# A change to a kernel

A Trainium2 kernel in Tile for eight cores. Each change is traced through the code before it is run; then its result is given, and at the end why.

## The inputs

From the reference program:

~~~python
D_MODEL = 2048
BATCH = 1
SEQ = 512
DEPTH = 1
GRID_W = 64
ROPE_THETA = 10000.0
Q_BLOCK = 128
EPS = 1e-6
HEAD_DIM = 128
HA = 8
HKV = 2
G_A = HA // HKV
HB = 8
QK_NOPE = 128
QK_ROPE = 64
V_DIM = 128
KV_RANK = 512
QK_B = QK_NOPE + QK_ROPE
W_QA = HA * HEAD_DIM
W_KA = HKV * HEAD_DIM
W_VA = HKV * HEAD_DIM
W_QB = HB * QK_B
W_CKV = KV_RANK
W_KPE = QK_ROPE
W_IN = W_QA + W_KA + W_VA + W_QB + W_CKV + W_KPE
MIX_A = HA * HEAD_DIM
MIX_B = HB * V_DIM
MIX_W = MIX_A + MIX_B
D_FF = 4 * D_MODEL
N_MOD = 6
kernel_name = "hybrid_gqa_mla_axialrope_block"
_drawn_inputs = setup_float32
def setup_float32(seed: int = 0) -> dict:
    key = jax.random.key(0)
    ks = jax.random.split(key, 20)
    f = jnp.float32
    def w(k, shape, fan_in):
        return jax.random.normal(k, shape, f) * (fan_in ** -0.5)
    def gain(k, shape):
        return 1.0 + 0.05 * jax.random.normal(k, shape, f)
    L = DEPTH
    return {
        "x": jax.random.normal(ks[0], (BATCH, SEQ, D_MODEL), f),
        "c": jax.random.normal(ks[1], (BATCH, D_MODEL), f),
        "w_ada": w(ks[2], (L, D_MODEL, N_MOD * D_MODEL), D_MODEL),
        "b_ada": 0.02 * jax.random.normal(ks[3], (L, N_MOD * D_MODEL), f),
        "g_pre_attn": gain(ks[4], (L, D_MODEL)),
        "w_in": w(ks[5], (L, D_MODEL, W_IN), D_MODEL),
        "g_q_a": gain(ks[6], (L, HEAD_DIM)),
        "g_k_a": gain(ks[7], (L, HEAD_DIM)),
        "g_ckv": gain(ks[8], (L, KV_RANK)),
        "w_kv_b": w(ks[9], (L, KV_RANK, HB * (QK_NOPE + V_DIM)), KV_RANK),
        "g_out_a": gain(ks[10], (L, MIX_A)),
        "g_out_b": gain(ks[11], (L, MIX_B)),
        "w_out": w(ks[12], (L, MIX_W, D_MODEL), MIX_W),
        "g_post_attn": gain(ks[13], (L, D_MODEL)),
        "g_pre_mlp": gain(ks[14], (L, D_MODEL)),
        "w_mlp_in": w(ks[15], (L, D_MODEL, D_FF), D_MODEL),
        "w_mlp_out": w(ks[16], (L, D_FF, D_MODEL), D_FF),
        "g_post_mlp": gain(ks[17], (L, D_MODEL)),
    }
def setup_float32(seed=0):
    import zlib
    import numpy as np
    out = dict(_drawn_inputs(seed))
    spreads = {}
    factors = {'g_pre_attn': 7.518,
     'g_q_a': 8.0,
     'g_k_a': 8.0,
     'g_ckv': 3.505,
     'g_out_a': 3.224,
     'g_out_b': 3.352}
    for name, (base, spread) in spreads.items():
        noise = np.random.default_rng([zlib.crc32(name.encode()), seed]).standard_normal(out[name].shape)
        drawn = base * np.exp(spread * noise) if base else spread * noise
        out[name] = __import__('jax').numpy.asarray(drawn.astype(out[name].dtype))
    for name, factor in factors.items():
        out[name] = (out[name] * factor).astype(out[name].dtype)
    return out
def setup_inputs():
    return {k: jnp.asarray(v).astype(jnp.bfloat16) for k, v in setup_float32(0).items()}
~~~

## The kernel

This version passes the check below. Parts that the changes do not touch are left out, as marked.

~~~python
import numpy as np
import ml_dtypes
import concourse.bass as bass
from concourse import mybir
BF = mybir.dt.bfloat16
F32 = mybir.dt.float32
ALU = mybir.AluOpType
ACT = mybir.ActivationFunctionType
AX = mybir.AxisListType
RG = [list(range(8))]
ALL = ("core_a", "core_b", "hbm")
EPS = 1e-6
def input_shard_spec():
    return {
        "w_kv_b": (None, None, ALL),
        "w_mlp_in": (None, None, ALL),
        "w_mlp_out": (None, ALL, None),
    }
def _rope_np(dim):
    t = np.arange(512)
    row, col = (t // 64).astype(np.float32), (t % 64).astype(np.float32)
    half = dim // 2
    inv = np.float32(10000.0) ** (-np.arange(0, half, 2, dtype=np.float32) / np.float32(half))
    ar, ac = row[:, None] * inv, col[:, None] * inv
    ang = np.concatenate([ar, ar, ac, ac], axis=-1).astype(np.float32)
    def lay(a):
        return a.reshape(4, 128, dim).transpose(1, 0, 2).reshape(128, 4 * dim)
    return lay(np.cos(ang)).astype(np.float32), lay(np.sin(ang)).astype(np.float32)
def kernel(tc, ins, outs):
    nc = tc.nc
    V, S, G, T = nc.vector, nc.scalar, nc.gpsimd, nc.tensor
    out = outs[0]
    def gate(later, *earlier, sync=True):
        kind = mybir.DependencyClass.Sync if sync else mybir.DependencyClass.NoSync
        for e in earlier:
            tc.add_manual_dep(later.ins, e.ins.name, mybir.DependencyInfo(kind, mybir.DependencyReason.DATA), reason="pace")
    p = np.arange(128)
    ident = np.eye(128, dtype=np.float32)
    selY = np.zeros((128, 2, 32), np.float32)
    for t in range(2):
        for i in range(16):
            selY[np.arange(8) * 16 + i, t, t * 16 + i] = 1
    selX = np.zeros((8, 128, 2, 32), np.float32)
    for k in range(8):
# ... lines 45 to 53 left out
    d_cb = nc.inline_tensor(cb, name="c_bf")
    d_cf = nc.inline_tensor(cf, name="c_f32")
    d_tab = nc.inline_tensor(ctab, name="c_tab")
    d_sx = nc.inline_tensor(selX.reshape(1024, 64).astype(ml_dtypes.bfloat16), name="c_selx")
    pid = nc.sync.partition_id()
# ... lines 59 to 61 left out
    with es:
# ... lines 63 to 65 left out
        K = 1024
        def ov(shape, dt, name, kb):
            return ovp.tile(shape, dt, name=name, tag=name, offset=int(kb * K))
        def st(shape, dt=BF, name=None, tag=None, bufs=1):
            return sb.tile(shape, dt, name=name, tag=tag or name, bufs=bufs)
        def ps(name, shape, dt=F32, tag="acc"):
            return psp.tile(shape, dt, name=name, tag=tag, bufs={"acc": 4, "tp": 2, "sm": 2}[tag])
        def xchg(pairs, stream, **kw):
            with tc.collective(replica_groups=RG, shared_outs=[o[:] for o, _ in pairs], sems=len(pairs), stream=stream) as cc:
                incs = [cc.remote_dma_broadcast_einops(o[:], i, remote_sem=s, **kw) for (o, i), s in zip(pairs, cc.sems)]
                trig = list(cc.triggers)
                for (o, _), s, n in zip(pairs, cc.sems, incs):
                    cc.wait_inc(s, n, acquire=[o[:]])
            return trig
        nc.scalar.preload_act_table_set("natural_log_exp_and_others")
        ET = mybir.EngineType
        es.enter_context(tc.manual_schedule(engines={ET.PE, ET.Activation, ET.DVE, ET.Pool}))
        DS = nc.sync.dma_start
        ct = st([128, 16], BF, "ct")
        DS(out=ct[:], in_=ins["c"][0, :].rearrange("(p j) -> p j", j=16))
        consb = st([128, 192], BF, "consb")
        DS(out=consb[:, 0:128], in_=d_cb[:, 0:128])
        x = ov([128, 4, 2048], BF, "x", 0)
        xin = ins["x"][0].rearrange("(t p) d -> p t d", p=128)
        DS(out=x[:, 0, :], in_=xin[:, 0, :])
        consf = st([128, 129], F32, "consf")
        wa = ins["w_ada"][0].rearrange("(p j) n -> p j n", j=16)
        ada1 = [ov([128, 4, 512], BF, f"ada1_{k}", 64 + 4 * k) for k in range(4)]
        bsl = st([128, 6], BF, "bsl")
        ba = ins["b_ada"][0]
        for k in range(4):
            DS(out=ada1[k][:, :, 0:256], in_=wa[:, 4 * k:4 * k + 4, bass.ds(pid * 256, 256)])
            DS(out=ada1[k][:, :, 256:512], in_=wa[:, 4 * k:4 * k + 4, bass.ds(pid * 256 + 2048, 256)])
            if k == 0:
                DS(out=consf[:, 0:1], in_=d_cf[:, 0:1])
                DS(out=bsl[:, 0:2], in_=ba[bass.ds(pid * 256, 256)].rearrange("(j p) -> p j", p=128))
                DS(out=bsl[:, 2:4], in_=ba[bass.ds(pid * 256 + 2048, 256)].rearrange("(j p) -> p j", p=128))
                DS(out=bsl[:, 4:6], in_=ins["g_pre_attn"][0, bass.ds(pid * 256, 256)].rearrange("(j p) -> p j", p=128))
# ... lines 104 to 112 left out
        s16 = consf[:, 0:1]
        def rstd(o, ss, n, w):
            tmp = st([128, w], F32, "rstdtmp%d" % w, bufs=2)
            S.activation(tmp[:], ss, ACT.Ln, bias=eps[:, 0:1], scale=1.0 / n)
            S.activation(o, tmp[:], ACT.Exp, scale=-0.5)
# ... lines 118 to 131 left out
        crep = st([128, 16, 32], BF, "crep")
        V.tensor_copy(crep[:, :, 0:16], chi[:].unsqueeze(2).broadcast_to([128, 16, 16]))
        V.tensor_copy(crep[:, :, 16:32], clo[:].unsqueeze(2).broadcast_to([128, 16, 16]))
        def matvec(tiles, name):
            acc = ps("mv_" + name, [128, 512], tag="sm")
            for k in range(4):
                for q in range(4):
                    T.matmul(acc[32 * q:32 * q + 32, :], lhsT=crep[:, 4 * k + q, :], rhs=tiles[k][:, q, :],
                             start=(k == 0), stop=(k == 3))
            rows = ov([128, 512], F32, "mvrows" + name, {"b0": 29, "b1": 113}[name])
            V.tensor_copy(rows[:], acc[:])
            return rows
        n_ev = [0]
        def evac(o, i, scale=None, e=None):
            n_ev[0] += 1
            if e == "S" or (e is None and n_ev[0] % 2):
                if scale is None:
                    return S.copy(o, i)
                return S.activation(o, i, ACT.Copy, scale=scale)
            if scale is None:
                return V.tensor_copy(o, i)
            return V.tensor_scalar(o, i, scale, None, ALU.mult)
        xT = ov([128, 16, 512], BF, "xT", 16)
        ssx = st([128, 4], F32, "ssx")
        rx = st([128, 4], F32, "rx")
        junkx = ov([128, 2048], BF, "junkx", 32)
        junk = st([128, 512], BF, "junk")
        def xsq(t):
            S.activation(junkx[:], x[:, t, :], ACT.Square, accum_out=ssx[:, t:t + 1])
        def xtr(t, gs, e):
            for g in gs:
                tp = ps("xtp", [128, 4, 128], BF, tag="acc")
                for c in range(4):
                    T.transpose(tp[:, c, :], x[:, t, (4 * g + c) * 128:(4 * g + c + 1) * 128], identb)
                evac(xT[:, 4 * g:4 * g + 4, 128 * t:128 * t + 128], tp[:], e=e[g % len(e)])
# ... lines 167 to 185 left out
        V.tensor_copy(shbf[:].rearrange("p (r j) -> p r j", j=2), modall[:, :, 0:2])
        shrep = [shbf[:, c:c + 1].broadcast_to([128, 128]) for c in range(16)]
        W = ov([128, 16, 520], BF, "W", 96)
        wi = ins["w_in"][0].rearrange("(c p) n -> p c n", p=128)
        for k in range(2):
            cs = slice(8 * k, 8 * k + 8)
            for d in (DS(out=W[:, cs, 0:64], in_=wi[:, cs, bass.ds(pid * 64 + 1024, 64)]),
                      DS(out=W[:, cs, 64:128], in_=wi[:, cs, bass.ds(pid * 64 + 3072, 64)]),
                      DS(out=W[:, cs, 128:136], in_=wi[:, cs, bass.ds(pid * 8 + 3584, 8)])):
                gate(d, mpsw)
        gqk = st([128, 2, 128], BF, "gqk")
        DS(out=gqk[:, 0, :], in_=ins["g_q_a"][0, :].partition_broadcast(128))
        DS(out=gqk[:, 1, :], in_=ins["g_k_a"][0, :].partition_broadcast(128))
        selX_ = st([128, 2, 32], BF, "selX")
        DS(out=selX_[:].rearrange("p a b -> p (a b)"), in_=d_sx[bass.ds(pid * 128, 128), :])
        tab = ov([128, 1536], F32, "tab", 112.5)
        DS(out=tab[:], in_=d_tab[:, :])
        DS(out=W[:, :, 136:264], in_=wi[:, :, bass.ds(pid * 128, 128)])
        DS(out=W[:, :, 264:520], in_=wi[:, :, bass.ds(pid * 192 + 1536, 256)])
        gcolf = st([128, 2], F32, "gcolf")
        gckvf = st([128, 4], F32, "gckvf")
        for c in range(16):
            evac(xT[:, c, :], xT[:, c, :], modall[:, c // 2, 2 + c % 2:3 + c % 2], e="V")
        xsq(2)
        xsq(3)
        rstd(rx[:], ssx[:], 2048, 4)
        t_cA = tab[:, 0:512].rearrange("p (t d) -> p t d", t=4)
        t_sA = tab[:, 512:1024].rearrange("p (t d) -> p t d", t=4)
        t_cB = tab[:, 1024:1280].rearrange("p (t d) -> p t d", t=4)
        t_sB = tab[:, 1280:1536].rearrange("p (t d) -> p t d", t=4)
        gtab = [ov([128, 4, 128], F32, f"gtab{k}", 118.5 + 2 * k) for k in range(4)]
        for k in range(2):
            gb = gqk[:, k, :].unsqueeze(1).broadcast_to([128, 4, 128])
            V.tensor_tensor(gtab[2 * k][:], t_cA, gb, ALU.mult)
            V.tensor_tensor(gtab[2 * k + 1][:], t_sA, gb, ALU.mult)
        psS = [ps(f"psS{t}", [128, 136]) for t in range(4)]
        bps = ps("bps", [128, 136], tag="sm")
        for c in range(16):
            T.matmul(bps[:], lhsT=shrep[c], rhs=W[:, c, 0:136], start=(c == 0), stop=(c == 15))
# ... lines 225 to 229 left out
        for t in range(4):
            kvw = V.scalar_tensor_tensor(kvs[:, t, :], psS[t][:], rx[:, t:t + 1], bias[:, 0:136], ALU.mult, ALU.add)
        kvg = ov([128, 8, 4, 136], BF, "kvg", 134.5)
        kvtrig = xchg([(kvg, kvs[:])], None, repeat="R p t f -> S p R t f")
        def proj(c0, c1, nm, tag):
            bp = ps("b" + nm, [128, c1 - c0], tag="sm")
            for c in range(16):
                T.matmul(bp[:], lhsT=shrep[c], rhs=W[:, c, c0:c1], start=(c == 0), stop=(c == 15))
            S.copy(bias[:, c0:c1], bp[:])
            def run(t):
                acc = ps("p" + nm, [128, c1 - c0], tag=tag)
                for c in range(16):
                    T.matmul(acc[:], lhsT=xT[:, c, 128 * t:128 * t + 128], rhs=W[:, c, c0:c1], start=(c == 0), stop=(c == 15))
                return acc
            return run
        big = []
        def bulk(first=None, lag=3, **kw):
            d = DS(**kw)
            if first is not None:
                gate(d, first)
            if len(big) >= lag:
                gate(d, big[-lag])
            big.append(d)
            return d
        gcol = st([128, 2], BF, "gcol")
        gate(DS(out=gcol[:, 0:1], in_=ins["g_out_a"][0, bass.ds(pid * 128, 128)].unsqueeze(1)), kvtrig[0])
        gate(DS(out=gcol[:, 1:2], in_=ins["g_out_b"][0, bass.ds(pid * 128, 128)].unsqueeze(1)), kvtrig[0])
        gckv = st([128, 4], BF, "gckv")
        gate(DS(out=gckv[:], in_=ins["g_ckv"][0].rearrange("(j p) -> p j", p=128)), kvtrig[0])
        bcol = st([128, 4, 2], BF, "bcol")
        gcol3 = st([128, 3, 2], BF, "gcol3")
        for k, m in enumerate((2, 3, 4, 5)):
            gate(DS(out=bcol[:, k, :], in_=ba[bass.ds(pid * 256 + 2048 * m, 256)].rearrange("(j p) -> p j", p=128)), kvtrig[0])
        for k, nm in enumerate(("g_post_attn", "g_pre_mlp", "g_post_mlp")):
            gate(DS(out=gcol3[:, k, :], in_=ins[nm][0, bass.ds(pid * 256, 256)].rearrange("(j p) -> p j", p=128)), kvtrig[0])
        gate(DS(out=consb[:, 128:192], in_=d_cb[:, 128:192]), kvtrig[0])
        gate(DS(out=consf[:, 1:129], in_=d_cf[:, 1:129]), kvtrig[0])
        wkv = st([128, 4, 256], BF, "wkv")
        bulk(first=kvtrig[0], out=wkv[:], in_=ins["w_kv_b"][0].rearrange("(c p) n -> p c n", p=128))
        wo = ov([128, 2, 2048], BF, "wo", 126.5)
        for h in range(2):
            bulk(first=kvtrig[0], out=wo[:, h, :], in_=ins["w_out"][0, bass.ds(pid * 128 + 1024 * h, 128), :])
        ada2 = []
        for gcp in range(2):
            tiles = [ov([128, 4, 512], BF, f"ada2_{gcp}_{k}", 64 + 16 * gcp + 4 * k) for k in range(4)]
            for k in range(4):
                for mm in range(2):
                    off = 2048 * (2 + 2 * gcp + mm)
                    bulk(out=tiles[k][:, :, 256 * mm:256 * mm + 256], in_=wa[:, 4 * k:4 * k + 4, bass.ds(pid * 256 + off, 256)])
            ada2.append(tiles)
        W1 = [ov([128, 8, 1024], BF, "W1a", 32), ov([128, 8, 1024], BF, "W1b", 48)]
        w1in = ins["w_mlp_in"][0].rearrange("(c p) n -> p c n", p=128)
        for c in range(16):
            bulk(out=W1[c // 8][:, c % 8, :], in_=w1in[:, c, :], lag=4)
        def rope(o, src, ctab_, stab_, D, E, nm, rs=None):
            a = st([128, 4, D], F32, "ropeA%d" % D, bufs=1)
            b = st([128, 4, D], F32, "ropeB%d" % D, bufs=1)
            if rs is None:
                E.tensor_tensor(a[:], src, ctab_, ALU.mult)
                E.tensor_tensor(b[:], src, stab_, ALU.mult)
            else:
                for t in range(4):
                    E.scalar_tensor_tensor(a[:, t, :], src[:, t, :], rs[:, t:t + 1], ctab_[:, t, :], ALU.mult, ALU.mult)
                    E.scalar_tensor_tensor(b[:, t, :], src[:, t, :], rs[:, t:t + 1], stab_[:, t, :], ALU.mult, ALU.mult)
            f = D // 4
            av = a[:].rearrange("p t (h w f) -> p (t h) w f", w=2, f=f)
            bv = b[:].rearrange("p t (h w f) -> p (t h) w f", w=2, f=f)
            oview = o.rearrange("p t (h w f) -> p (t h) w f", w=2, f=f)
            E.tensor_tensor(oview[:, :, 0, :], av[:, :, 0, :], bv[:, :, 1, :], ALU.subtract)
            E.tensor_tensor(oview[:, :, 1, :], av[:, :, 1, :], bv[:, :, 0, :], ALU.add)
        def tpose4(dst, src, D, e):
            tp = ps("tp4", [128, 512], BF, tag="tp")
            for t in range(4):
                T.transpose(tp[0:D, 128 * t:128 * t + 128], src(t), identb)
            evac(dst, tp[0:D, :], e=e)
        qaf = ov([128, 4, 128], F32, "qaf", 144)
        qproj = proj(136, 264, "qa", "acc")
        for t in range(4):
            acc = qproj(t)
            V.scalar_tensor_tensor(qaf[:, t, :], acc[:], rx[:, t:t + 1], bias[:, 136:264], ALU.mult, ALU.add)
        xown = st([128, 2, 512], BF, "xown")
        def xownf(hf, e):
            gp = ps("xo", [128, 512], tag="sm")
            for t in range(2):
                for q in range(4):
                    T.matmul(gp[32 * q:32 * q + 32, :], lhsT=selX_[:, t, :], rhs=x[:, 2 * hf + t, 512 * q:512 * q + 512], start=(t == 0), stop=(t == 1))
            evac(xown[:, hf, :], gp[:], e=e)
        ssq = st([128, 4], F32, "ssq")
        rq = st([128, 4], F32, "rq")
        for t in range(4):
            S.activation(junk[:, 0:128], qaf[:, t, :], ACT.Square, accum_out=ssq[:, t:t + 1])
        rstd(rq[:], ssq[:], 128, 4)
        scA = st([128, 4], F32, "scA")
        nscA = st([128, 4], F32, "nscA")
        S.activation(scA[:], rq[:], ACT.Copy, scale=128 ** -0.5)
        S.activation(nscA[:], rq[:], ACT.Copy, scale=-(128 ** -0.5))
        qar = st([128, 4, 128], BF, "qar")
        rope(qar[:], qaf[:], gtab[0][:], gtab[1][:], 128, V, "qa")
        qn = st([128, 4, 128], BF, "qn")
        qpf = ov([128, 4, 64], F32, "qpf", 146)
        qprojb = proj(264, 456, "qb", "sm")
        def qbp(t):
            acc = qprojb(t)
            V.scalar_tensor_tensor(qn[:, t, :], acc[:, 0:128], rx[:, t:t + 1], bias[:, 264:392], ALU.mult, ALU.add)
            V.scalar_tensor_tensor(qpf[:, t, :], acc[:, 128:192], rx[:, t:t + 1], bias[:, 392:456], ALU.mult, ALU.add)
        qbp(0)
        ckT = ov([128, 4, 512], BF, "ckT", 151)
        def ckt(c, e):
            tp = ps("tpc", [128, 512], BF, tag="tp")
            for t in range(4):
                for o in range(2):
                    T.transpose(tp[64 * o:64 * o + 64, 128 * t:128 * t + 128], kvg[:, 2 * c + o, t, 64:128], identb)
            evac(ckT[:, c, :], tp[:], gckvf[:, c:c + 1], e=e)
        ssc = st([128, 4], F32, "ssc")
        rc = st([128, 4], F32, "rc")
        def sscf(t):
            S.activation(junk[:, 0:512].rearrange("p (r c) -> p r c", r=8), kvg[:, :, t, 64:128], ACT.Square, accum_out=ssc[:, t:t + 1])
        grp = (pidg // 4) * 2
        kaf = ov([128, 4, 128], F32, "kaf", 149)
        va = st([128, 4, 128], BF, "va")
        kpf = st([128, 4, 64], F32, "kpf")
        G.tensor_copy(kaf[:].rearrange("p t (r c) -> p r t c", r=2), kvg[:, bass.ds(grp, 2), :, 0:64])
        G.tensor_copy(kpf[:].rearrange("p t (r c) -> p r t c", r=8), kvg[:, :, :, 128:136])
        G.tensor_copy(va[:].rearrange("p t (r c) -> p r t c", r=2), kvg[:, bass.ds(grp + 4, 2), :, 0:64])
        G.tensor_copy(gckvf[:], gckv[:])
        kpr = st([128, 4, 64], BF, "kpr")
        rope(kpr[:], kpf[:], t_cB, t_sB, 64, G, "kp")
        ssk = st([128, 4], F32, "ssk")
        rk = st([128, 4], F32, "rk")
        for t in range(4):
            S.activation(junk[:, 0:128], kaf[:, t, :], ACT.Square, accum_out=ssk[:, t:t + 1])
        rstd(rk[:], ssk[:], 128, 4)
        kar = st([128, 4, 128], BF, "kar")
        ckt(0, "S")
        sscf(0)
        rope(kar[:], kaf[:], gtab[2][:], gtab[3][:], 128, V, "ka", rk)
        ckt(1, "S")
        qaT = st([128, 512], BF, "qaT")
        kaT = st([128, 512], BF, "kaT")
        tpose4(qaT[:], lambda t: qar[:, t, :], 128, "V")
        qbp(1)
        sscf(1)
        sscf(2)
        ckt(2, "S")
        tpose4(kaT[:], lambda t: kar[:, t, :], 128, "V")
        sscf(3)
        rstd(rc[:], ssc[:], 512, 4)
        G.tensor_copy(gcolf[:], gcol[:])
        kvb = st([128, 4, 256], BF, "kvb")
        def kvmm(t, e):
            acc = ps("kvps", [128, 256], tag=("sm", "tp")[t % 2])
            for c in range(4):
                T.matmul(acc[:], lhsT=ckT[:, c, 128 * t:128 * t + 128], rhs=wkv[:, c, :], start=(c == 0), stop=(c == 3))
            evac(kvb[:, t, :], acc[:], rc[:, t:t + 1], e=e)
        kpT = st([64, 512], BF, "kpT")
        knT = st([128, 512], BF, "knT")
        qnT = st([128, 512], BF, "qnT")
        qpT = st([64, 512], BF, "qpT")
        qpr = st([128, 4, 64], BF, "qpr")
        grows = ov([128, 4, 512], BF, "grows", 96)
        msend = st([128, 4, 2], F32, "msend")
        mgat = st([128, 8, 4, 2], F32, "mgat")
        mgb = st([128, 8, 4, 2], BF, "mgb")
        def gates_col(gcp, rows):
            mp = ps("mp", [128, 4], tag="tp")
            for k in range(4):
                T.matmul(mp[:, k:k + 1], lhsT=rows[:, 128 * k:128 * k + 128], rhs=s16, start=True, stop=True)
            V.tensor_tensor(msend[:, 2 * gcp:2 * gcp + 2, :].rearrange("p a b -> p (a b)"), mp[:], bcol[:, 2 * gcp:2 * gcp + 2, :].rearrange("p a b -> p (a b)"), ALU.add)
        def gates_send():
            V.tensor_tensor(msend[:, 0, :], msend[:, 0, :], gcol3[:, 0, :], ALU.mult)
            V.scalar_tensor_tensor(msend[:, 2, :], msend[:, 2, :], 1.0, gcol3[:, 1, :], ALU.add, ALU.mult)
            V.tensor_tensor(msend[:, 3, :], msend[:, 3, :], gcol3[:, 2, :], ALU.mult)
            xchg([(mgat, msend[:])], None, repeat="R p a b -> S p R a b")
        def gates_bc(m):
            if m == 0:
                V.tensor_copy(mgb[:], mgat[:])
            gp = ps("gp", [128, 512], tag="sm")
            for j in range(4):
                for q in range(4):
                    T.matmul(gp[32 * q:32 * q + 32, 128 * j:128 * j + 128], lhsT=mgb[:, 2 * q + j // 2, m, j % 2:j % 2 + 1].broadcast_to([128, 32]),
                             rhs=identb, start=True, stop=True)
            evac(grows[:, m, :], gp[:])
# ... lines 412 to 414 left out
        def score(u):
            h, t = u // 4, u % 4
            qs = slice(128 * t, 128 * t + 128)
            s_ps = ps("s_ps", [128, 512])
            if h == 0:
                T.matmul(s_ps[:], lhsT=qaT[:, qs], rhs=kaT[:], start=True, stop=True)
            else:
                T.matmul(s_ps[:], lhsT=qnT[:, qs], rhs=knT[:], start=True, stop=False)
                T.matmul(s_ps[:], lhsT=qpT[:, qs], rhs=kpT[:], start=False, stop=True)
            mx = st([128, 1], F32, "mx", bufs=4)
            V.reduce_max(mx[:], s_ps[:], axis=AX.X)
            nm = st([128, 1], F32, "nm", bufs=4)
            V.tensor_scalar(nm[:], mx[:], nscA[:, t:t + 1] if h == 0 else -scB, None, ALU.mult)
            P = st([128, 512], BF, "P", bufs=4)
            ls = st([128, 1], F32, "ls", bufs=8)
            S.activation(P[:], s_ps[:], ACT.Exp, bias=nm[:, 0:1], scale=scA[:, t:t + 1] if h == 0 else scB, accum_out=ls[:, 0:1])
            Ps[u] = (P, ls)
        def trans(u, e):
            h, t = u // 4, u % 4
            P, ls = Ps[u]
            if t % 2 == 0:
                PTs[u // 2] = st([128, 4, 256], BF, "PT", bufs=2)
            tp = ps("tpp", [128, 4, 128], BF, tag="tp")
            for c in range(4):
                T.transpose(tp[:, c, :], P[:, 128 * c:128 * c + 128], identb)
            evac(PTs[u // 2][:, :, 128 * (t % 2):128 * (t % 2) + 128], tp[:], e=e)
            V.reciprocal(rls[:, h, t:t + 1], ls[:])
        def pv(g):
            h = g // 2
            o_ps = ps("o_ps", [128, 256], tag="sm")
            for c in range(4):
                T.matmul(o_ps[:], lhsT=va[:, c, :] if h == 0 else kvb[:, c, 128:256], rhs=PTs[g][:, c, :], start=(c == 0), stop=(c == 3))
            oT = st([128, 256], BF, "oT", bufs=3)
            sq = st([128, 256], BF, "sq", bufs=3)
            V.tensor_scalar(oT[:], o_ps[:], gcolf[:, h:h + 1], None, ALU.mult)
            S.activation(sq[:], o_ps[:], ACT.Square)
            zs = [ov([128, 2050], BF, f"zs{g}{tt}", (0, 0, 8.125, 80.5)[g] + 4.0625 * tt) for tt in range(2)]
            oTs[g] = (oT, sq, zs)
        def zproj(g, tt, tag="acc"):
            h = g // 2
            oT, sq, zs = oTs[g]
            t = 2 * (g % 2) + tt
            r = rls[:, h, t:t + 1]
            sp = ps("ssp", [128, 1], tag="tp")
            T.matmul(sp[:], lhsT=sq[:, 128 * tt:128 * tt + 128], rhs=ones[:, 0:1], start=True, stop=True)
            V.tensor_scalar(zs[tt][:, 2048:2049], sp[:], r, r, ALU.mult, ALU.mult)
            V.tensor_copy(zs[tt][:, 2049:2050], ones[:, 0:1])
            for n in range(4):
                acc = ps("zacc", [128, 512], tag=tag)
                T.matmul(acc[:], lhsT=oT[:, 128 * tt:128 * tt + 128], rhs=wo[:, h, 512 * n:512 * n + 512], start=True, stop=True)
                evac(zs[tt][:, 512 * n:512 * n + 512], acc[:], r)
        ZR = [[16.25, 20.375, 24.5, 104], [64, 68.125, 72.25, 76.375]]
        def zsend(hf):
            pairs = []
            for h in range(2):
                zs = oTs[2 * h + hf][2]
                zr = [ov([128, 2050], BF, f"zr{h}{hf}{tt}", ZR[hf][2 * h + tt]) for tt in range(2)]
                pairs += [(zr[tt], zs[tt][:]) for tt in range(2)]
                zrs[2 * h + hf] = zr
            xchg(pairs, "z", rearrange="R (S i) c -> S (R i) c")
        def row_ss(src):
            ss = st([128, 1], F32, "rr", bufs=2)
            S.activation(junk[:], src, ACT.Square, accum_out=ss[:])
            hp = ps("hp", [128, 1], tag="tp")
            T.matmul(hp[:], lhsT=hhf, rhs=ss[:], start=True, stop=True)
            return hp
        def rstdb(o, ss, b):
            tmp = st([128, 1], F32, "rstdtmp1", bufs=2)
            S.activation(tmp[:], ss, ACT.Ln, bias=b[:, 0:1], scale=1.0 / 2048)
            S.activation(o, tmp[:], ACT.Exp, scale=-0.5)
        x1s, h2g = {}, {}
        htrig = []
        def post(hf):
            ssz = ps("ssz", [128, 2], tag="tp")
            psz = []
            for h in range(2):
                zr = zrs[2 * h + hf]
                pz = ps(f"pz{h}", [128, 512], tag="sm")
                for tt in range(2):
                    for q in range(4):
                        T.matmul(pz[32 * q:32 * q + 32, :], lhsT=selYb[:, tt, :], rhs=zr[tt][:, 512 * q:512 * q + 512], start=(tt == 0), stop=(tt == 1))
                for tt in range(2):
                    for q in range(4):
                        T.matmul(ssz[32 * q:32 * q + 32, h:h + 1], lhsT=selYb[:, tt, :], rhs=zr[tt][:, 2048:2049], start=(tt == 0), stop=(tt == 1))
                psz.append(pz)
            za = ov([128, 512], F32, f"za{hf}", 89 + 2 * hf)
            S.copy(za[:], psz[0][:])
            lab = st([128, 2], F32, "lab", bufs=2)
            S.activation(lab[:], ssz[:], ACT.Ln, bias=eps[:, 0:1], scale=1.0 / 1024)
            ebias = st([128, 1], F32, "ebias", bufs=2)
            V.tensor_scalar(ebias[:], ssz[:, 1:2], EPS / 1024, EPS * EPS, ALU.mult, ALU.add)
            rat = st([128, 1], F32, "rat", bufs=2)
            V.tensor_tensor(rat[:], lab[:, 1:2], lab[:, 0:1], ALU.subtract)
            S.activation(rat[:], rat[:], ACT.Exp, scale=0.5)
            zt = ov([128, 512], F32, f"zt{hf}", 155)
            V.scalar_tensor_tensor(zt[:], za[:], rat[:, 0:1], psz[1][:], ALU.mult, ALU.add)
            yield
            rz = st([128, 1], F32, "rz", bufs=2)
            hp = row_ss(zt[:])
            V.tensor_tensor(zt[:], zt[:], grows[:, 0, :], ALU.mult)
            rstdb(rz[:], hp[:], ebias)
            x1 = ov([128, 512], F32, f"x1_{hf}", 151 + 2 * hf)
            V.scalar_tensor_tensor(x1[:], zt[:], rz[:, 0:1], xown[:, hf, :], ALU.mult, ALU.add)
            x1s[hf] = x1
            yield
            r2 = st([128, 1], F32, "r2", bufs=2)
            hp = row_ss(x1[:])
            V.tensor_tensor(zt[:], x1[:], grows[:, 2, :], ALU.mult)
            rstdb(r2[:], hp[:], eps)
            h2 = st([128, 512], BF, "h2", bufs=1)
            V.scalar_tensor_tensor(h2[:], zt[:], r2[:, 0:1], grows[:, 1, :], ALU.mult, ALU.add)
            yield
            tp = ps("h2tp", [128, 4, 128], BF, tag="tp")
            for j in range(4):
                T.transpose(tp[:, j, :], h2[:, 128 * j:128 * j + 128], identb)
            hs = st([128, 4, 128], BF, "h2s", bufs=2)
            S.copy(hs[:, 0:2, :], tp[:, 0:2, :])
            V.tensor_copy(hs[:, 2:4, :], tp[:, 2:4, :])
            hg = ov([128, 8, 4, 128], BF, f"h2g{hf}", (112.5, 134.5)[hf])
            htrig.extend(xchg([(hg, hs[:])], "h", repeat="R p j f -> S p R j f"))
            h2g[hf] = hg
        uT = ov([128, 8, 512], BF, "uT", 142.5)
        def mlp1(hf, m):
            acc = ps("uacc", [128, 256])
            for q in range(4):
                for j in range(4):
                    kc = 4 * q + j
                    T.matmul(acc[:].rearrange("p (r f) -> p r f", r=8), lhsT=W1[kc // 8][:, kc % 8, 128 * m:128 * m + 128],
                             rhs=h2g[hf][:, :, j, 32 * q:32 * q + 32], start=(kc == 0), stop=(kc == 15))
            ur = st([128, 256], BF, "ur", bufs=2)
            S.activation(ur[:].rearrange("p (t r i) -> p r t i", t=2, r=8), acc[:].rearrange("p (r t i) -> p r t i", r=8, t=2), ACT.Relu)
            V.tensor_tensor(uT[:, m, 256 * hf:256 * hf + 256], ur[:], ur[:], ALU.mult)
# ... lines 547 to 562 left out
        def ysum(hf, ns):
            if hf not in ypss:
                ypss[hf] = ps(f"Y{hf}", [128, 512], tag="sm")
            for tt in range(2):
                for n in ns:
                    T.matmul(ypss[hf][32 * n:32 * n + 32, :], lhsT=selYb[:, tt, :], rhs=yrs[hf, n][:, tt, :], start=(tt == 0), stop=(tt == 1))
        def final(hf, yps):
# ... lines 570 to 576 left out
            for e in range(2):
                sl = slice(256 * e, 256 * e + 256)
                ob = ov([128, 256], BF, f"ob{hf}{e}", 108 + hf + 0.5 * e)
                V.scalar_tensor_tensor(ob[:], of[:, sl], ry[:, 0:1], x1s[hf][:, sl], ALU.mult, ALU.add)
                og = ov([128, 8, 256], BF, f"og{hf}{e}", (112.5, 134.5)[hf] + 4 * e)
                pairs.append((og, ob[:]))
            xchg(pairs, "o", repeat="R p f -> S p R f")
            for e in range(2):
                for q in range(4):
                    for tt in range(2):
                        r0 = 256 * hf + 128 * tt
                        eng = (nc.sync, nc.scalar)[tt] if hf else nc.sync
                        eng.dma_start(out=out[0, r0:r0 + 128, 512 * q + 256 * e:512 * q + 256 * e + 256].rearrange("(r i) c -> i r c", i=16),
                                      in_=pairs[e][0][32 * q + 16 * tt:32 * q + 16 * tt + 16, :, :])
        score(0)
        score(1)
        qbp(2)
        ckt(3, "V")
        qbp(3)
        rope(qpr[:], qpf[:], t_cB, t_sB, 64, G, "qp")
        kvmm(0, "S")
        trans(0, "V")
        kvmm(1, "V")
        trans(1, "S")
        kvmm(2, "S")
        kvmm(3, "V")
        tpose4(qnT[:], lambda t: qn[:, t, :], 128, "S")
        xownf(0, "S")
        tpose4(kpT[:], lambda t: kpr[:, t, :], 64, "V")
        pv(0)
        tpose4(knT[:], lambda t: kvb[:, t, 0:128], 128, "S")
        tpose4(qpT[:], lambda t: qpr[:, t, :], 64, "V")
        xownf(1, "S")
        score(4)
        score(5)
        zproj(0, 0)
        trans(4, "S")
        zproj(0, 1)
        trans(5, "V")
        rows0 = matvec(ada2[0], "b0")
        pv(2)
        score(2)
        score(3)
        zproj(2, 0)
        rows1 = matvec(ada2[1], "b1")
        zproj(2, 1)
        zsend(0)
        gates_col(0, rows0)
        gates_col(1, rows1)
        gates_send()
        trans(2, "S")
        trans(3, "V")
        score(6)
        score(7)
        pv(1)
        for m in range(3):
            gates_bc(m)
        trans(6, "S")
        trans(7, "V")
        p0, p1 = post(0), post(1)
        next(p0, None)
        pv(3)
        next(p0, None)
        zproj(1, 0)
        next(p0, None)
        next(p0, None)
        zproj(1, 1)
        zproj(3, 0)
        zproj(3, 1)
        zsend(1)
        W2 = [ov([128, 4, 2048], BF, f"W2_{k}", 16 * k) for k in range(2)]
        w2in = ins["w_mlp_out"][0].rearrange("(c p) n -> p c n", p=128)
        def w2load(k):
            for m in range(4):
                bulk(first=htrig[k] if m < 3 else None, out=W2[k][:, m, :], in_=w2in[:, 4 * k + m, :])
        w2load(0)
        gates_bc(3)
        for m in range(8):
            mlp1(0, m)
            if 2 <= m <= 5:
                next(p1, None)
        w2load(1)
        for m in range(8):
# ... lines 660 to 672 left out
~~~

## The check

Each version is built for the chip and then run in the instruction-level simulator with its race detector on. The run must end, and the outputs must be finite and agree with the reference within bounds. A version can fail by a data race, a semaphore race, a deadlock, NaN or inf, wrong values, a read of memory that it has not written, or a refusal by the build. The simulator fills memory that was never written with NaN and refuses most reads of bytes that still belong to an earlier tile. Tile gives a tile its slot at its first write; tiles of one tag take their slots in the order in which the code first writes them, while other ready work may be reordered; a deadlock over slots is found when the kernel is built.

## Change 1, to the kernel above

~~~diff
--- before.py
+++ after.py
@@ -24,7 +24,9 @@
     ar, ac = row[:, None] * inv, col[:, None] * inv
     ang = np.concatenate([ar, ar, ac, ac], axis=-1).astype(np.float32)
     def lay(a):
-        return a.reshape(4, 128, dim).transpose(1, 0, 2).reshape(128, 4 * dim)
+        d = a.shape[1] // 2
+        a = a.reshape(4, 128, 2 * d)
+        return np.concatenate([a[:, :, 0:d // 2].transpose(1, 0, 2).reshape(128, -1), a[0, :, d:d + d // 2]], 1)
     return lay(np.cos(ang)).astype(np.float32), lay(np.sin(ang)).astype(np.float32)
 def kernel(tc, ins, outs):
     nc = tc.nc
@@ -84,7 +86,7 @@
         ct = st([128, 16], BF, "ct")
         DS(out=ct[:], in_=ins["c"][0, :].rearrange("(p j) -> p j", j=16))
         consb = st([128, 192], BF, "consb")
-        DS(out=consb[:, 0:128], in_=d_cb[:, 0:128])
+        DS(out=consb[:], in_=d_cb[:, :])
         x = ov([128, 4, 2048], BF, "x", 0)
         xin = ins["x"][0].rearrange("(t p) d -> p t d", p=128)
         DS(out=x[:, 0, :], in_=xin[:, 0, :])
@@ -138,7 +140,7 @@
                 for q in range(4):
                     T.matmul(acc[32 * q:32 * q + 32, :], lhsT=crep[:, 4 * k + q, :], rhs=tiles[k][:, q, :],
                              start=(k == 0), stop=(k == 3))
-            rows = ov([128, 512], F32, "mvrows" + name, {"b0": 29, "b1": 113}[name])
+            rows = ov([128, 512], F32, "mvrows" + name, {"b0": 147, "b1": 155.25}[name])
             V.tensor_copy(rows[:], acc[:])
             return rows
         n_ev = [0]
@@ -198,8 +200,20 @@
         DS(out=gqk[:, 1, :], in_=ins["g_k_a"][0, :].partition_broadcast(128))
         selX_ = st([128, 2, 32], BF, "selX")
         DS(out=selX_[:].rearrange("p a b -> p (a b)"), in_=d_sx[bass.ds(pid * 128, 128), :])
-        tab = ov([128, 1536], F32, "tab", 112.5)
+        tab = ov([128, 480], F32, "tab", 112.5)
         DS(out=tab[:], in_=d_tab[:, :])
+        gcol = st([128, 2], BF, "gcol")
+        DS(out=gcol[:, 0:1], in_=ins["g_out_a"][0, bass.ds(pid * 128, 128)].unsqueeze(1))
+        DS(out=gcol[:, 1:2], in_=ins["g_out_b"][0, bass.ds(pid * 128, 128)].unsqueeze(1))
+        gckv = st([128, 4], BF, "gckv")
+        DS(out=gckv[:], in_=ins["g_ckv"][0].rearrange("(j p) -> p j", p=128))
+        bcol = st([128, 4, 2], BF, "bcol")
+        gcol3 = st([128, 3, 2], BF, "gcol3")
+        for k in range(2):
+            DS(out=bcol[:, :, k], in_=ba.rearrange("(m d) -> m d", m=6)[2:6, bass.ds(pid * 256 + 128 * k, 128)].rearrange("m p -> p m"))
+        for k, nm in enumerate(("g_post_attn", "g_pre_mlp", "g_post_mlp")):
+            DS(out=gcol3[:, k, :], in_=ins[nm][0, bass.ds(pid * 256, 256)].rearrange("(j p) -> p j", p=128))
+        DS(out=consf[:, 1:129], in_=d_cf[:, 1:129])
         DS(out=W[:, :, 136:264], in_=wi[:, :, bass.ds(pid * 128, 128)])
         DS(out=W[:, :, 264:520], in_=wi[:, :, bass.ds(pid * 192 + 1536, 256)])
         gcolf = st([128, 2], F32, "gcolf")
@@ -209,15 +223,25 @@
         xsq(2)
         xsq(3)
         rstd(rx[:], ssx[:], 2048, 4)
-        t_cA = tab[:, 0:512].rearrange("p (t d) -> p t d", t=4)
-        t_sA = tab[:, 512:1024].rearrange("p (t d) -> p t d", t=4)
-        t_cB = tab[:, 1024:1280].rearrange("p (t d) -> p t d", t=4)
-        t_sB = tab[:, 1280:1536].rearrange("p (t d) -> p t d", t=4)
         gtab = [ov([128, 4, 128], F32, f"gtab{k}", 118.5 + 2 * k) for k in range(4)]
+        def expand(E, o, k, d, g):
+            f = d // 4
+            k0 = k * 160 if d == 128 else 320 + k * 80
+            row = tab[:, k0:k0 + 4 * f].rearrange("p (t f) -> p t f", f=f)
+            col = tab[:, k0 + 4 * f:k0 + 5 * f].unsqueeze(1).broadcast_to([128, 4, f])
+            for h, src in enumerate((row, col)):
+                for w in range(2):
+                    e = 2 * h + w
+                    dst = o[:, :, f * e:f * e + f]
+                    if g is None:
+                        E.tensor_copy(dst, src)
+                    else:
+                        E.tensor_tensor(dst, src, g[:, f * e:f * e + f].unsqueeze(1).broadcast_to([128, 4, f]), ALU.mult)
+        tB = [st([128, 4, 64], F32, f"tB{k}") for k in range(2)]
         for k in range(2):
-            gb = gqk[:, k, :].unsqueeze(1).broadcast_to([128, 4, 128])
-            V.tensor_tensor(gtab[2 * k][:], t_cA, gb, ALU.mult)
-            V.tensor_tensor(gtab[2 * k + 1][:], t_sA, gb, ALU.mult)
+            for m in range(2):
+                expand(V, gtab[2 * k + m], m, 128, gqk[:, k, :])
+        t_cB, t_sB = tB[0][:], tB[1][:]
         psS = [ps(f"psS{t}", [128, 136]) for t in range(4)]
         bps = ps("bps", [128, 136], tag="sm")
         for c in range(16):
@@ -230,6 +254,8 @@
         for t in range(4):
             kvw = V.scalar_tensor_tensor(kvs[:, t, :], psS[t][:], rx[:, t:t + 1], bias[:, 0:136], ALU.mult, ALU.add)
         kvg = ov([128, 8, 4, 136], BF, "kvg", 134.5)
+        for m in range(2):
+            expand(G, tB[m], m, 64, None)
         kvtrig = xchg([(kvg, kvs[:])], None, repeat="R p t f -> S p R t f")
         def proj(c0, c1, nm, tag):
             bp = ps("b" + nm, [128, c1 - c0], tag="sm")
@@ -251,19 +277,6 @@
                 gate(d, big[-lag])
             big.append(d)
             return d
-        gcol = st([128, 2], BF, "gcol")
-        gate(DS(out=gcol[:, 0:1], in_=ins["g_out_a"][0, bass.ds(pid * 128, 128)].unsqueeze(1)), kvtrig[0])
-        gate(DS(out=gcol[:, 1:2], in_=ins["g_out_b"][0, bass.ds(pid * 128, 128)].unsqueeze(1)), kvtrig[0])
-        gckv = st([128, 4], BF, "gckv")
-        gate(DS(out=gckv[:], in_=ins["g_ckv"][0].rearrange("(j p) -> p j", p=128)), kvtrig[0])
-        bcol = st([128, 4, 2], BF, "bcol")
-        gcol3 = st([128, 3, 2], BF, "gcol3")
-        for k, m in enumerate((2, 3, 4, 5)):
-            gate(DS(out=bcol[:, k, :], in_=ba[bass.ds(pid * 256 + 2048 * m, 256)].rearrange("(j p) -> p j", p=128)), kvtrig[0])
-        for k, nm in enumerate(("g_post_attn", "g_pre_mlp", "g_post_mlp")):
-            gate(DS(out=gcol3[:, k, :], in_=ins[nm][0, bass.ds(pid * 256, 256)].rearrange("(j p) -> p j", p=128)), kvtrig[0])
-        gate(DS(out=consb[:, 128:192], in_=d_cb[:, 128:192]), kvtrig[0])
-        gate(DS(out=consf[:, 1:129], in_=d_cf[:, 1:129]), kvtrig[0])
         wkv = st([128, 4, 256], BF, "wkv")
         bulk(first=kvtrig[0], out=wkv[:], in_=ins["w_kv_b"][0].rearrange("(c p) n -> p c n", p=128))
         wo = ov([128, 2, 2048], BF, "wo", 126.5)
@@ -279,34 +292,54 @@
             ada2.append(tiles)
         W1 = [ov([128, 8, 1024], BF, "W1a", 32), ov([128, 8, 1024], BF, "W1b", 48)]
         w1in = ins["w_mlp_in"][0].rearrange("(c p) n -> p c n", p=128)
-        for c in range(16):
-            bulk(out=W1[c // 8][:, c % 8, :], in_=w1in[:, c, :], lag=4)
-        def rope(o, src, ctab_, stab_, D, E, nm, rs=None):
+        def w1load(k, first=None):
+            for c in range(8):
+                bulk(first=first if c < 4 else None, out=W1[k][:, c, :], in_=w1in[:, 8 * k + c, :], lag=4)
+        w1load(0)
+        def rope(o, src, ctab_, stab_, D, E, ts, rs=None):
+            n = len(ts)
+            sl = slice(ts[0], ts[-1] + 1)
             a = st([128, 4, D], F32, "ropeA%d" % D, bufs=1)
             b = st([128, 4, D], F32, "ropeB%d" % D, bufs=1)
             if rs is None:
-                E.tensor_tensor(a[:], src, ctab_, ALU.mult)
-                E.tensor_tensor(b[:], src, stab_, ALU.mult)
+                E.tensor_tensor(a[:, 0:n], src[:, sl], ctab_[:, sl], ALU.mult)
+                E.tensor_tensor(b[:, 0:n], src[:, sl], stab_[:, sl], ALU.mult)
             else:
-                for t in range(4):
+                for t in ts:
                     E.scalar_tensor_tensor(a[:, t, :], src[:, t, :], rs[:, t:t + 1], ctab_[:, t, :], ALU.mult, ALU.mult)
                     E.scalar_tensor_tensor(b[:, t, :], src[:, t, :], rs[:, t:t + 1], stab_[:, t, :], ALU.mult, ALU.mult)
             f = D // 4
-            av = a[:].rearrange("p t (h w f) -> p (t h) w f", w=2, f=f)
-            bv = b[:].rearrange("p t (h w f) -> p (t h) w f", w=2, f=f)
-            oview = o.rearrange("p t (h w f) -> p (t h) w f", w=2, f=f)
+            av = a[:, 0:n].rearrange("p t (h w f) -> p (t h) w f", w=2, f=f)
+            bv = b[:, 0:n].rearrange("p t (h w f) -> p (t h) w f", w=2, f=f)
+            oview = o[:, sl].rearrange("p t (h w f) -> p (t h) w f", w=2, f=f)
             E.tensor_tensor(oview[:, :, 0, :], av[:, :, 0, :], bv[:, :, 1, :], ALU.subtract)
             E.tensor_tensor(oview[:, :, 1, :], av[:, :, 1, :], bv[:, :, 0, :], ALU.add)
-        def tpose4(dst, src, D, e):
+        def tpose4(dst, src, D, e, ts=(0, 1, 2, 3)):
             tp = ps("tp4", [128, 512], BF, tag="tp")
-            for t in range(4):
+            a, b = 128 * ts[0], 128 * ts[-1] + 128
+            for t in ts:
                 T.transpose(tp[0:D, 128 * t:128 * t + 128], src(t), identb)
-            evac(dst, tp[0:D, :], e=e)
+            evac(dst[:, a:b], tp[0:D, a:b], e=e)
         qaf = ov([128, 4, 128], F32, "qaf", 144)
-        qproj = proj(136, 264, "qa", "acc")
-        for t in range(4):
-            acc = qproj(t)
+        qproja = proj(136, 264, "qa", "acc")
+        ssq = st([128, 4], F32, "ssq")
+        rq = st([128, 4], F32, "rq")
+        scA = st([128, 4], F32, "scA")
+        nscA = st([128, 4], F32, "nscA")
+        qar = st([128, 4, 128], BF, "qar")
+        def qap(t):
+            acc = qproja(t)
             V.scalar_tensor_tensor(qaf[:, t, :], acc[:], rx[:, t:t + 1], bias[:, 136:264], ALU.mult, ALU.add)
+            S.activation(junk[:, 0:128], qaf[:, t, :], ACT.Square, accum_out=ssq[:, t:t + 1])
+        def qan(ts):
+            sl = slice(ts[0], ts[-1] + 1)
+            rstd(rq[:, sl], ssq[:, sl], 128, 2)
+            S.activation(scA[:, sl], rq[:, sl], ACT.Copy, scale=128 ** -0.5)
+            S.activation(nscA[:, sl], rq[:, sl], ACT.Copy, scale=-(128 ** -0.5))
+            rope(qar, qaf, gtab[0], gtab[1], 128, V, ts)
+        qap(0)
+        qap(1)
+        qan((0, 1))
         xown = st([128, 2, 512], BF, "xown")
         def xownf(hf, e):
             gp = ps("xo", [128, 512], tag="sm")
@@ -314,17 +347,6 @@
                 for q in range(4):
                     T.matmul(gp[32 * q:32 * q + 32, :], lhsT=selX_[:, t, :], rhs=x[:, 2 * hf + t, 512 * q:512 * q + 512], start=(t == 0), stop=(t == 1))
             evac(xown[:, hf, :], gp[:], e=e)
-        ssq = st([128, 4], F32, "ssq")
-        rq = st([128, 4], F32, "rq")
-        for t in range(4):
-            S.activation(junk[:, 0:128], qaf[:, t, :], ACT.Square, accum_out=ssq[:, t:t + 1])
-        rstd(rq[:], ssq[:], 128, 4)
-        scA = st([128, 4], F32, "scA")
-        nscA = st([128, 4], F32, "nscA")
-        S.activation(scA[:], rq[:], ACT.Copy, scale=128 ** -0.5)
-        S.activation(nscA[:], rq[:], ACT.Copy, scale=-(128 ** -0.5))
-        qar = st([128, 4, 128], BF, "qar")
-        rope(qar[:], qaf[:], gtab[0][:], gtab[1][:], 128, V, "qa")
         qn = st([128, 4, 128], BF, "qn")
         qpf = ov([128, 4, 64], F32, "qpf", 146)
         qprojb = proj(264, 456, "qb", "sm")
@@ -333,6 +355,7 @@
             V.scalar_tensor_tensor(qn[:, t, :], acc[:, 0:128], rx[:, t:t + 1], bias[:, 264:392], ALU.mult, ALU.add)
             V.scalar_tensor_tensor(qpf[:, t, :], acc[:, 128:192], rx[:, t:t + 1], bias[:, 392:456], ALU.mult, ALU.add)
         qbp(0)
+        qpr = st([128, 4, 64], BF, "qpr")
         ckT = ov([128, 4, 512], BF, "ckT", 151)
         def ckt(c, e):
             tp = ps("tpc", [128, 512], BF, tag="tp")
@@ -353,7 +376,7 @@
         G.tensor_copy(va[:].rearrange("p t (r c) -> p r t c", r=2), kvg[:, bass.ds(grp + 4, 2), :, 0:64])
         G.tensor_copy(gckvf[:], gckv[:])
         kpr = st([128, 4, 64], BF, "kpr")
-        rope(kpr[:], kpf[:], t_cB, t_sB, 64, G, "kp")
+        rope(kpr, kpf, t_cB, t_sB, 64, G, (0, 1, 2, 3))
         ssk = st([128, 4], F32, "ssk")
         rk = st([128, 4], F32, "rk")
         for t in range(4):
@@ -362,12 +385,13 @@
         kar = st([128, 4, 128], BF, "kar")
         ckt(0, "S")
         sscf(0)
-        rope(kar[:], kaf[:], gtab[2][:], gtab[3][:], 128, V, "ka", rk)
+        rope(kar, kaf, gtab[2], gtab[3], 128, V, (0, 1, 2, 3), rk)
         ckt(1, "S")
         qaT = st([128, 512], BF, "qaT")
         kaT = st([128, 512], BF, "kaT")
-        tpose4(qaT[:], lambda t: qar[:, t, :], 128, "V")
+        tpose4(qaT[:], lambda t: qar[:, t, :], 128, "V", (0, 1))
         qbp(1)
+        rope(qpr, qpf, t_cB, t_sB, 64, G, (0, 1))
         sscf(1)
         sscf(2)
         ckt(2, "S")
@@ -385,7 +409,6 @@
         knT = st([128, 512], BF, "knT")
         qnT = st([128, 512], BF, "qnT")
         qpT = st([64, 512], BF, "qpT")
-        qpr = st([128, 4, 64], BF, "qpr")
         grows = ov([128, 4, 512], BF, "grows", 96)
         msend = st([128, 4, 2], F32, "msend")
         mgat = st([128, 8, 4, 2], F32, "mgat")
@@ -448,7 +471,7 @@
             sq = st([128, 256], BF, "sq", bufs=3)
             V.tensor_scalar(oT[:], o_ps[:], gcolf[:, h:h + 1], None, ALU.mult)
             S.activation(sq[:], o_ps[:], ACT.Square)
-            zs = [ov([128, 2050], BF, f"zs{g}{tt}", (0, 0, 8.125, 80.5)[g] + 4.0625 * tt) for tt in range(2)]
+            zs = [ov([128, 2050], BF, f"zs{g}{tt}", (134.5, 0, 48, 80.5)[g] + 4.0625 * tt) for tt in range(2)]
             oTs[g] = (oT, sq, zs)
         def zproj(g, tt, tag="acc"):
             h = g // 2
@@ -463,7 +486,8 @@
                 acc = ps("zacc", [128, 512], tag=tag)
                 T.matmul(acc[:], lhsT=oT[:, 128 * tt:128 * tt + 128], rhs=wo[:, h, 512 * n:512 * n + 512], start=True, stop=True)
                 evac(zs[tt][:, 512 * n:512 * n + 512], acc[:], r)
-        ZR = [[16.25, 20.375, 24.5, 104], [64, 68.125, 72.25, 76.375]]
+        ztrig = []
+        ZR = [[64, 68.0625, 72.125, 151], [16.25, 20.375, 24.5, 104.0625]]
         def zsend(hf):
             pairs = []
             for h in range(2):
@@ -471,7 +495,7 @@
                 zr = [ov([128, 2050], BF, f"zr{h}{hf}{tt}", ZR[hf][2 * h + tt]) for tt in range(2)]
                 pairs += [(zr[tt], zs[tt][:]) for tt in range(2)]
                 zrs[2 * h + hf] = zr
-            xchg(pairs, "z", rearrange="R (S i) c -> S (R i) c")
+            ztrig.extend(xchg(pairs, "z", rearrange="R (S i) c -> S (R i) c"))
         def row_ss(src):
             ss = st([128, 1], F32, "rr", bufs=2)
             S.activation(junk[:], src, ACT.Square, accum_out=ss[:])
@@ -590,56 +614,63 @@
                                       in_=pairs[e][0][32 * q + 16 * tt:32 * q + 16 * tt + 16, :, :])
         score(0)
         score(1)
-        qbp(2)
         ckt(3, "V")
-        qbp(3)
-        rope(qpr[:], qpf[:], t_cB, t_sB, 64, G, "qp")
         kvmm(0, "S")
+        tpose4(qnT[:], lambda t: qn[:, t, :], 128, "V", (0, 1))
+        kvmm(1, "S")
+        kvmm(2, "V")
+        tpose4(kpT[:], lambda t: kpr[:, t, :], 64, "V")
+        kvmm(3, "S")
+        tpose4(qpT[:], lambda t: qpr[:, t, :], 64, "V", (0, 1))
+        tpose4(knT[:], lambda t: kvb[:, t, 0:128], 128, "S")
         trans(0, "V")
-        kvmm(1, "V")
-        trans(1, "S")
-        kvmm(2, "S")
-        kvmm(3, "V")
-        tpose4(qnT[:], lambda t: qn[:, t, :], 128, "S")
-        xownf(0, "S")
-        tpose4(kpT[:], lambda t: kpr[:, t, :], 64, "V")
-        pv(0)
-        tpose4(knT[:], lambda t: kvb[:, t, 0:128], 128, "S")
-        tpose4(qpT[:], lambda t: qpr[:, t, :], 64, "V")
-        xownf(1, "S")
         score(4)
         score(5)
-        zproj(0, 0)
+        trans(1, "S")
+        pv(0)
+        qap(2)
+        zproj(0, 0, "sm")
         trans(4, "S")
+        trans(5, "V")
+        pv(2)
+        rows0 = matvec(ada2[0], "b0")
         zproj(0, 1)
-        trans(5, "V")
-        rows0 = matvec(ada2[0], "b0")
-        pv(2)
+        zproj(2, 0)
+        zproj(2, 1)
+        zsend(0)
+        w1load(1, ztrig[-1])
+        qap(3)
+        qbp(2)
+        qan((2, 3))
+        qbp(3)
+        rope(qpr, qpf, t_cB, t_sB, 64, G, (2, 3))
+        tpose4(qaT[:], lambda t: qar[:, t, :], 128, "V", (2, 3))
+        tpose4(qnT[:], lambda t: qn[:, t, :], 128, "S", (2, 3))
         score(2)
         score(3)
-        zproj(2, 0)
         rows1 = matvec(ada2[1], "b1")
-        zproj(2, 1)
-        zsend(0)
         gates_col(0, rows0)
         gates_col(1, rows1)
         gates_send()
+        tpose4(qpT[:], lambda t: qpr[:, t, :], 64, "V", (2, 3))
+        score(6)
+        score(7)
+        xownf(0, "S")
+        p0, p1 = post(0), post(1)
         trans(2, "S")
         trans(3, "V")
-        score(6)
-        score(7)
         pv(1)
+        next(p0, None)
         for m in range(3):
             gates_bc(m)
         trans(6, "S")
         trans(7, "V")
-        p0, p1 = post(0), post(1)
-        next(p0, None)
         pv(3)
         next(p0, None)
-        zproj(1, 0)
+        xownf(1, "V")
         next(p0, None)
         next(p0, None)
+        zproj(1, 0)
         zproj(1, 1)
         zproj(3, 0)
         zproj(3, 1)
~~~

### Trace

**Step 1. The diff in order.**
- `lay` keeps the row part of four tiles and one column part; `tab` shrinks to [128, 480] f32 at 112.5.
- `consb` is loaded whole.
- `mvrows` b0 moves from 29 to 147, b1 from 113 to 155.25.
- Small loads (`gcol`, `gckv`, `bcol`, `gcol3`, `consf[:, 1:129]`) lose their `kvtrig` gate; `bcol` loads as two DMAs.
- `expand` builds `gtab` on Vector and new `tB` on GpSimd.
- `W1` is split into `w1load(0)` and `w1load(1, ztrig[-1])`.
- `rope`, `tpose4`, `qap`, `qan` work on tile subsets; `qpr` is made earlier.
- `zs` g=0 moves to 134.5 and g=2 to 48; `ZR` is rewritten.
- The main sequence is reordered, with one `zproj` on tag `sm`.

**Step 2. Do the tables keep their values?** For dim 128, `d`=64 and `d // 2`=32. The row part is 4·32=128 wide and the column part is `a[0, :, 64:96]`, 32 wide: 160. For dim 64: 64+16=80. The sum is 2·160+2·80=480, the width of `tab`. The column angle uses t % 64, and 128·t+p gives p % 64 in every tile, so one copy serves. `expand` takes `k0`=0,160 or 320,400, then `row` of 4f and `col` of f. Blocks e=0,1 get row and e=2,3 get col, matching `[ar, ar, ac, ac]`. The gain slice `g[:, f*e:f*e + f]` follows the destination column, as the old product did. The concatenation of `ctab` is left out; the order cA, sA, cB, sB is what the old slices required. The values agree.

**Step 3. The regrouped loads.** `bcol[:, :, k]` takes rows 2..5 of the [6, 2048] view at pid·256+128k, so bcol[p, m, k] = ba[2048(m+2)+pid·256+128k+p]. The old `(j p) -> p j` gives the same with j=k. Destination and source are both [128, 4], with dim 0 as the partition. `gckv` is loaded before `G.tensor_copy(gckvf[:], gckv[:])`, `gcol` before its copy, `consf[:, 1:129]` before the `hhf` use. All keep a writer.

**Step 4. `rope` and `tpose4` on subsets.** For `ts`=(2,3), n=2 and `sl`=2:4. The products fill `a[:, 0:2]` from `src[:, 2:4]`; the views read `a[:, 0:n]` and `o[:, 2:4]`. In the `rs` branch `ts` is all four, so `a[:, t]` and `a[:, 0:4]` coincide. No stale element is read. `tpose4` with (0,1) writes and evacuates columns 0..255, and with (2,3) columns 256..511; `tp[0:D, a:b]` never reads an unwritten column. `G` sees only SBUF operands, among them `tab`, `tB`, `qpf`, `kpf`.

**Step 5. Does each score have its operands?** `score(0)` and `score(1)` read `qaT[:, 0:256]`, made by the first `tpose4`, and `scA`/`nscA` 0..1 from `qan((0, 1))`. `score(4)` and `score(5)` read `qnT` and `qpT` 0..255; `qbp(0)`, `qbp(1)` and `rope(qpr, ..., (0, 1))` precede them, and `knT` follows `kvmm(3)`. `score(2)` and `score(3)` follow `qan((2, 3))` and the second `qaT`. `score(6)` and `score(7)` follow the second `qpT`. `zproj(2, 1)` needs `rls[:, 1, 1]` from `trans(5)`, already written.

**Step 6. Can a rotating tag close a cycle?** P, four slots: 0,1,4,5, then 2,3,6,7; their predecessors are consumed by `trans` 0,1,4,5, all earlier in program order. PT, two slots: groups 0,2,1,3, each consumed by its `pv` before the second next. `oT`/`sq`, three: `pv(3)` is fourth and needs `zproj(0, 1)`, long past. PSUM `sm`: `pv`, `zproj(0, 0, "sm")`, `matvec`, `qbp`, `xownf` and `post` read their banks in the same call before the next reuse. `ssz` on `tp` is read in stage one. No reader of an old slot lies after the new writer.

**Step 7. Overlay addresses.** A `zs` or `zr` tile is 4100 bytes.
- `zs` g=0 spans 134.5 to 142.57, over `kvg` (134.5–143). The last `kvg` reads are `ckt(3)` and `sscf(3)`, before `zproj(0, 0)`.
- `zs` g=2 spans 48 to 56.07 under `W1b`. Its reads are the sends in `zsend(0)`; `w1load(1)` comes after and Tile makes the tile wait for release.
- `zs` g=1 at 0–8.07 lies over `x`; `xownf(1, "V")` precedes `zproj(1, 0)`.
- `ZR[0]` at 64–76.13 lies over `ada2[0]`, read by `rows0` before. Its fourth, 151–155.004, lies over `ckT`, finished at `kvmm(3)`.
- `ZR[1]` lies over `xT` and `W`; `qbp(3)` is past.
- `x1_0` at 151 is written in stage two, after stage one read `zr`.
- `zt` at 155 overlaps b1 (155.25–157.25); `gates_col(1, rows1)` is past.
- `h2g1` and `uT` come after `zs` g=0 was sent.

**Step 8. Is 147–149 free for `rows0`?** `qpf` ends at 147 and `kaf` begins at 149. The printed tiles leave the hole empty. `bias` and `kvs` are made in lines left out. `bias` is still read by `qap(3)` and `qbp(2)` after `rows0`; were it placed at 147, `V.tensor_copy(rows[:], acc[:])` would wait on a later Vector read. A `bias` under `ZR[0]` at 151–155.004 would make `zsend(0)` wait for those reads, and before it the first write of `ckT`, which lies there too. Nothing printed puts it there, so this stays an unseen risk. The 29-to-147 move itself fits `xT` now living past `rows0`.

**Step 9. Queues and gates.** `ztrig` is filled by `zsend(0)` before `ztrig[-1]` is read. `w1load(1)` waits on a trigger that needs `ada2[0]`, `wkv` and `wo`, all earlier bulk loads; nothing before `zsend(0)` needs `W1b`. The first W2 load takes `big[-3]`, a `W1b` load, and `htrig[0]`. `rope(qpr, ..., (2, 3))` on `G` comes after the exchange, which depends on no later `G` work. For DMAs the Trainium skill states that only the full completion semaphore orders data; here Tile emits those waits.

**Step 10. Space.** `tB` adds 2 KiB and b1 reaches 157.25 where the last printed tile ended at 157. The printed `st` tiles come near 47 KiB, but the left-out ones prevent a total, and the page's usable 208 KiB is not far away. This remains open.

**Step 11. Weighing.** No printed line gives a fault. The riskiest new access is the `rows0` write at 147 while `bias`, `xT` and `W` are live; the `xT` and `W` parts are closed by `{"b0": 147, "b1": 155.25}`, the `bias` part rests on unseen lines. A slot deadlock there ranks first among the remaining doubts, the space limit second. The forecast is that the version passes.

Verdict before the run: it passes the check (chance of passing: 77 in 100).

### Result

The version passed the check.

## Why change 1 passed

A near version deadlocked:

~~~text
concourse.bass_interp.DeadlockException: Deadlock detected!
Tile mvrowsb1_1181 (needed by I-1182, InstTensorCopy from kernel.py::144) is waiting for a slot of tag 'mvrowsb1' (without tag= or offset=, a tile's tag is its name) of pool 'ov' (bufs=1); live tiles on the bytes of that tag's free slots: zr101_1044.
If tiles on the same bytes must be live at the same time, give one of them other bytes, for example with offset= or a larger ring window.
Core 0, ins I-1188, InstTensorTensor from kernel.py::420 deadlocked waiting for instruction I-1182, InstTensorCopy from kernel.py::144 to start in instruction I-1188
[cut]
~~~

From that version to this one:

~~~diff
--- before.py
+++ after.py
@@ -141,5 +141,5 @@
                     T.matmul(acc[32 * q:32 * q + 32, :], lhsT=crep[:, 4 * k + q, :], rhs=tiles[k][:, q, :],
                              start=(k == 0), stop=(k == 3))
-            rows = ov([128, 512], F32, "mvrows" + name, {"b0": 147, "b1": 155}[name])
+            rows = ov([128, 512], F32, "mvrows" + name, {"b0": 147, "b1": 155.25}[name])
             V.tensor_copy(rows[:], acc[:])
             return rows
~~~

The deciding place is the end of `zr101`. `ZR[0]` puts it at 151, byte 154624, and [128, 2050] BF takes 4100 bytes a partition, so it ends at 158724, which is 4 bytes past 155 KiB. `"b1": 155.25` starts at 158976, 252 bytes above.

At 155, as in the near version, the two share those 4 bytes. In the new order `zsend(0)` writes `zr101` before `rows1 = matvec(ada2[1], "b1")`, so `mvrowsb1` needs the slot while `zr101` is live. Its last readers are the `pz` and `ssz` matmuls of `post(0)`, first reached by `next(p0, None)` after `pv(1)`. Those come after `gates_col(1, rows1)`, whose matmuls need the very copy that waits; if the engines listed in `manual_schedule` keep the written order, as their listing and the wait of I-1188, a Vector instruction of `gates_col`, on I-1182 suggest, the loop closes on the Tensor or Vector queue. The message names `mvrowsb1`, its InstTensorCopy I-1182 and the live tile `zr101_1044`; the rule that a tile needs free bytes at its first write is the message's and the check's.

In the kernel before the change, `b1` was at 113 and no `ZR[0]` tile reached it. In the version that passed, `zt` at 155 does overlap both tiles, yet is written after `zr101` and `rows1` have had their last reads.

On a chip. No chip run of this version is shown, and a pass in the simulator leaves that open.

The trace in hindsight. The forecast was right. Step 7 decided it: it prints `zr101` as "151–155.004" and b1 as "155.25–157.25", which suffices, but it tests b1 only against `zt` and never says that this gap, 252 bytes, avoids a loop between `rows1` and `post(0)`. One sentence of step 8, "The printed tiles leave the hole empty", is false as written: `uT` at 142.5 takes 8 KiB, so it spans 142.5–150.5 and covers 147–149. It does no harm, because `uT` is first written in `mlp1(0, m)`, after `gates_col(0, rows0)` has read `rows0`. Steps 8 and 10 rest on left-out lines: where `bias` and `kvs` lie, and the space total. The pass settles that the build found no slot deadlock and room for every tile; it does not show where `bias` lies. Steps 8 and 11 took `bias` as the first slot risk, while the near version's deadlock lay between two printed tiles.

To carry over. When fixed-offset tiles are moved and the order is rewritten, compute each tile's end in bytes, including widths such as 2050 columns that do not fill whole KiB, and check every overlapping pair for a new tile first written before the old one's last reader.
